# A change to a kernel

A Trainium2 kernel in raw Bass. Each change is traced through the code before it is run; then its result is given, and at the end why.

## The inputs

From the reference program:

~~~python
D_MODEL = 1024
BATCH = 1
SEQ = 512
DEPTH = 1
DEC_BATCH = 8
DEC_SEQ = 4
PAST_LEN = 4096
PAGE_SIZE = 128
MIX_WIDTH = D_MODEL
HGRN_WIDTH = MIX_WIDTH // 2
HGRN_HEADS = 4
HGRN_HEAD_DIM = HGRN_WIDTH // HGRN_HEADS
HGRN_KEY_DIM = 128
HGRN_KEY_WIDTH = HGRN_HEADS * HGRN_KEY_DIM
CONV_DIM = MIX_WIDTH - HGRN_WIDTH
CONV_GROUPS = 8
CONV_K = 3
IN_SIZES = [HGRN_KEY_WIDTH, HGRN_KEY_WIDTH, HGRN_WIDTH, HGRN_WIDTH,
            CONV_DIM, CONV_DIM, CONV_DIM]
N_IN = sum(IN_SIZES)
N_EXPERTS = 16
N_EXPERT_GROUPS = 4
EXPERTS_PER_GROUP = N_EXPERTS // N_EXPERT_GROUPS
TOP_K = 2
EXPERT_FF = 512
CHUNK = 64
ALPHA = (2 * DEPTH) ** 0.25
BETA = (8 * DEPTH) ** -0.25
LN_EPS = 1e-5
RMS_EPS = 1e-6
kernel_name = "hgrn2_shortconv_parallel_moe_decoder_step"
_drawn_inputs = setup_inputs
def setup_inputs(seed: int = 0) -> dict:
    key = jax.random.key(seed)
    ks = jax.random.split(key, 20)
    nrm = jax.random.normal
    f32 = jnp.float32
    return {
        "x_prompt": nrm(ks[0], (BATCH, SEQ, D_MODEL), f32),
        "x_sample": nrm(ks[1], (DEC_BATCH, DEC_SEQ, D_MODEL), f32),
        "state_hgrn": 0.5 * nrm(ks[2], (DEPTH, DEC_BATCH, HGRN_HEADS, HGRN_KEY_DIM, HGRN_HEAD_DIM), f32),
        "state_conv": nrm(ks[3], (DEPTH, DEC_BATCH, CONV_K - 1, CONV_DIM), f32),
        "w_in": nrm(ks[4], (DEPTH, D_MODEL, N_IN), f32) * D_MODEL ** -0.5,
        "w_out": nrm(ks[5], (DEPTH, MIX_WIDTH, D_MODEL), f32) * (MIX_WIDTH ** -0.5 * BETA),
        "lower_bounds": nrm(ks[6], (DEPTH, HGRN_KEY_WIDTH), f32),
        "hgrn_norm_g": 1.0 + 0.02 * nrm(ks[7], (DEPTH, HGRN_WIDTH), f32),
        "conv_w": nrm(ks[8], (DEPTH, CONV_K, CONV_DIM), f32) * CONV_K ** -0.5,
        "conv_norm_g": 1.0 + 0.02 * nrm(ks[9], (DEPTH, CONV_DIM), f32),
        "ln1_g": 1.0 + 0.02 * nrm(ks[10], (DEPTH, D_MODEL), f32),
        "ln1_b": 0.02 * nrm(ks[11], (DEPTH, D_MODEL), f32),
        "ln2_g": 1.0 + 0.02 * nrm(ks[12], (DEPTH, D_MODEL), f32),
        "ln2_b": 0.02 * nrm(ks[13], (DEPTH, D_MODEL), f32),
        "w_router": nrm(ks[14], (D_MODEL, N_EXPERTS), f32) * D_MODEL ** -0.5,
        "router_bias": 0.01 * nrm(ks[15], (N_EXPERTS,), f32),
        "w_gate": nrm(ks[16], (DEPTH, N_EXPERTS, D_MODEL, EXPERT_FF), f32) * D_MODEL ** -0.5,
        "w_up": nrm(ks[17], (DEPTH, N_EXPERTS, D_MODEL, EXPERT_FF), f32) * D_MODEL ** -0.5,
        "w_down": nrm(ks[18], (DEPTH, N_EXPERTS, EXPERT_FF, D_MODEL), f32) * (EXPERT_FF ** -0.5 * BETA),
    }
def setup_inputs(seed=0):
    import zlib
    import numpy as np
    out = dict(_drawn_inputs(seed))
    spreads = {}
    factors = {'ln2_g': 8.329, 'ln2_b': 7.927, 'router_bias': 3.388, 'hgrn_norm_g': 4.1}
    for name, (base, spread) in spreads.items():
        noise = np.random.default_rng([zlib.crc32(name.encode()), seed]).standard_normal(out[name].shape)
        drawn = base * np.exp(spread * noise) if base else spread * noise
        out[name] = __import__('jax').numpy.asarray(drawn.astype(out[name].dtype))
    for name, factor in factors.items():
        out[name] = (out[name] * factor).astype(out[name].dtype)
    return out
~~~

## The kernel

This version passes the check below. Parts that the changes do not touch are left out, as marked.

~~~python
from contextlib import ExitStack
import numpy as np
import concourse.bass as bass
from concourse import mybir
F32 = mybir.dt.float32
F32R = mybir.dt.float32r
U8 = mybir.dt.uint8
I32 = mybir.dt.int32
BF16 = mybir.dt.bfloat16
U32 = mybir.dt.uint32
ALU = mybir.AluOpType
ACT = mybir.ActivationFunctionType
AX = mybir.AxisListType.X
P = 128
D = 1024
KT = D // P
SEQ, DB, DS = 512, 8, 4
NS = DB * DS
T = SEQ + NS
HT = T // 2
NTT = (T + P - 1) // P
H = 4
NC = SEQ // P
LEVELS = 7
SLEVELS = 2
CW = 256
N_IN = 3584
NCH = N_IN // CW
NWO = D // CW
UW = 2 + SEQ + DB * (2 + DS)
E, TOPG, FF = 16, 4, 512
NRAW = 8
RING = 4
NOV = 8
NBLK = E + NOV
ALPHA = float(2 ** 0.25)
LN_EPS, RMS_EPS = 1e-5, 1e-6
ORDER = [("f", 2), ("f", 3), ("q", 0), ("q", 1), ("v", 4), ("v", 5), ("gc", 10), ("gc", 11),
# ... lines 39 to 46 left out
BY_DVE = ("cx", "gb")
# ... lines 48 to 57 stand in the diff
    c[:, C_ID:C_ID + P] = np.eye(P)
# ... lines 59 to 63 left out
    c[:, C_RST:C_RST + T] = np.where(t < SEQ, t % P != 0, (t - SEQ) % DS != 0)
# ... lines 65 to 70 stand in the diff
    s[:, SM_VAL:SM_VAL + NTT] = (np.arange(NTT)[None, :] * P + p[:, None]) < T
# ... lines 72 to 79 left out
def build(nc, a):
    ctx = ExitStack()
    def sem(name):
        return ctx.enter_context(nc.semaphore(name))
    with ctx:
        x1_dram = nc.dram_tensor("x1_by_token", (T, D), F32, kind="Internal").ap()
        yg_dram = nc.dram_tensor("y_by_slot", (NBLK * P, D), F32, kind="Internal").ap()
        FW = 35472
        FA = ctx.enter_context(nc.sbuf_tensor("FA", [P, FW], F32))
        RA = ctx.enter_context(nc.sbuf_tensor("RA", [P, 68 * 256], F32R))
        masks = ctx.enter_context(nc.sbuf_tensor("masks", [P, LEVELS * P], U8))
        itab = ctx.enter_context(nc.sbuf_tensor("itab", [P, 16], I32))
        ids = ctx.enter_context(nc.sbuf_tensor("ids", [P, NBLK], I32))
        slot_i = ctx.enter_context(nc.sbuf_tensor("slot_i", [P, 2 * NTT], I32))
        bank = [ctx.enter_context(nc.psum_tensor(f"bank{i}", [P, 512], F32)) for i in range(8)]
        def fa(off, n):
            return FA[:, off:off + n]
        const = fa(0, C_N)
        ident, tri = const[:, C_ID:C_ID + P], const[:, C_TRI:C_TRI + P]
        ones = const[:, C_ONE:C_ONE + P]
# ... lines 100 to 106 stand in the diff
        s0_decay = fa(o_small + 88 + H * NC, DB * H)
        rt = fa(o_small + 136, 464)
        assert o_small + 600 <= 2048
        K = 256
# ... lines 111 to 120 left out
        Z0 = Q0 + 3 * H * T
        z = heads(Z0)
        yc = heads(Z0)
        E0 = Z0 + H * T
# ... lines 125 to 128 left out
        U0 = AT0 + H * NC * P + H * NS
# ... lines 130 to 145 left out
        xr = fa(E0, NTT * D).rearrange("p (t n) -> p t n", t=NTT)
# ... lines 147 to 158 left out
        xg = [fa(56 * K, D), fa(60 * K, D)]
# ... lines 160 to 171 stand in the diff
        s_id, s_w0, s_h0, s_l0 = sem("ident_in"), sem("w0_first_half_in"), sem("hi_first_half"), sem("lo_first_half")
# ... lines 173 to 179 left out
        s_zero, s_fill = sem("zero_tile"), sem("slots_filled")
        s_abs, s_lnf, s_b = sem("abs_z"), sem("ln1p"), sem("b_ready")
        s_d, s_e, s_z, s_p, s_pc = sem("exponent"), sem("decay"), sem("decayed_qk"), sem("pairs"), sem("pairs_used")
        s_ps = sem("sample_pairs_used")
# ... lines 184 to 190 stand in the diff
        s_csq, s_cms, s_crt, s_crc, s_cbc = (sem("conv_squares"), sem("conv_mean_square"), sem("conv_root"),
                                             sem("conv_reciprocal"), sem("conv_scale_spread"))
        s_cf, s_ch, s_cl = sem("conv_row_f32"), sem("conv_row_hi"), sem("conv_row_lo")
        s_hg, s_sg = sem("o_gain_in"), sem("silu_g_scaled")
        s_qm = sem("q_masked")
        s_osq, s_red, s_ort, s_on, s_ot, s_oh_, s_ol = (sem("o_squares"), sem("o_mean_square"), sem("o_root"), sem("o_normed"),
                                                       sem("o_transposed"), sem("o_hi"), sem("o_lo"))
        s_xr, s_lnp, s_lnp2, s_wr = sem("residual_in"), sem("ln1_params_in"), sem("ln2_params_in"), sem("router_in")
        s_xr0 = sem("residual_zeroed")
        s_w, s_wc = sem("mix_out"), sem("mix_added")
# ... lines 201 to 206 left out
        m_raw = [sem(f"moe_raw_in{i}") for i in range(NRAW)]
        m_xg = [sem(f"moe_x_in{i}") for i in range(2)]
        m_t, m_th, m_tl = sem("moe_x_transposed"), sem("moe_xT_hi"), sem("moe_xT_lo")
        m_hi, m_lo, m_use = sem("moe_hi"), sem("moe_lo"), sem("moe_chunk_used")
        m_sg, m_h, m_ht, m_hh, m_hl = sem("moe_silu"), sem("moe_h"), sem("moe_h_transposed"), sem("moe_hT_hi"), sem("moe_hT_lo")
# ... lines 212 to 218 stand in the diff
# ... lines 219 to 242 left out
        def x_place(m):
            n = P if m % NTT < 4 else NS
            c0 = P if m == 2 * NTT - 1 else 0
            return bank[x_bank(m)][:, c0:c0 + 4 * n]
        def sum_banks(tt):
# ... lines 248 to 259 stand in the diff
        ra = lambda i: rt[:, 88 + i * NE:88 + (i + 1) * NE]
        t3 = lambda v: v.rearrange("p (t e) -> p t e", t=NTT)
        t4 = lambda v: v.rearrange("p (x e) -> p x e", e=TOPG)
        r_l, r_p, r_o1, r_o2 = ra(0), ra(1), ra(2), ra(3)
# ... lines 264 to 269 stand in the diff
            return bank[((7, 4, 5, 0, 3), (6, 7, 4, 5, 0))[half][tt]]
# ... lines 271 to 289 left out
        def count_of(bi, j):
            if isinstance(bi, int) and bi == 0:
                return {0: 1, 1: 2, 4: 3, 5: 4}[j]
            if isinstance(bi, int) and bi == E:
                return 6 * E - 2 + j - 1
            return 6 * bi + j - 1
# ... lines 296 to 318 left out
        def _(sp):
# ... lines 320 to 360 left out
            sp.wait_ge(s_o, NTT)
            sp.wait_ge(s_xr0, 1)
            sp.dma_start(xr[:, 0:4, :], a["x_prompt"][0].rearrange("(t p) n -> p t n", p=P)).then_inc(s_xr, 16)
# ... lines 364 to 370 stand in the diff
            sp.dma_start(a["out_hgrn_sample"][0].rearrange("b h k v -> k b h v"), s0).then_inc(s_sto, 16)
            for i, name in ((2, "ln2_g"), (3, "ln2_b")):
                sp.dma_start(ln[:, i, :], a[name].broadcast_to([P, D])).then_inc(s_lnp2, 16)
# ... lines 374 to 380 left out
            def load(n, src):
                slot, _ = raw_place(n)
# ... lines 383 to 396 stand in the diff
            load(1, source(1, 0, None))
# ... lines 398 to 400 left out
            for tt in range(NTT):
# ... lines 402 to 421 stand in the diff
                        with sp.If(v < n_over):
                            e = sp.value_load(itab[0:1, bass.ds(v + 1, 1)], min_val=0, max_val=E - 1)
                            for o, j in enumerate(OV_ORDER):
                                sp.wait_ge(m_lo, 6 * E + 6 * v + o + 1 - NRAW)
# ... lines 426 to 440 left out
        def _(pool):
# ... lines 442 to 450 stand in the diff
# ... lines 451 to 500 left out
            def store(bi, par):
                pool.wait_ge(m_ya, bi + 1)
                pool.wait_ge(m_yd, bi + 1)
                pool.dma_start(y_slot[bi], ysb[par]).then_inc(m_st[par], 16)
            def step(bi, par):
                pool.wait_ge(m_t, bi)
# ... lines 507 to 518 stand in the diff
                for v in range(NOV):
# ... lines 520 to 538 stand in the diff
            def link(ins):
                chain[0] += 1
                ins.then_inc(s_ac, 1)
                act.wait_ge(s_ac, chain[0])
# ... lines 543 to 590 left out
            for o in range(NCH + 1):
# ... lines 592 to 619 left out
                if o == NCH:
                    for g in range(2):
                        act.wait_ge(s_cms, g + 1)
                        nc.scalar.activation(r_conv[:, g * HT:(g + 1) * HT], bank[6 + g][0:8, 0:HT], ACT.Sqrt,
                                             bias=eps_rms[0:8, :], scale=1.0 / 64).then_inc(s_crt, 1)
            evacuate(NCH - 1)
# ... lines 626 to 631 stand in the diff
                rows = P if tt < 4 else NS
                act.wait_ge(s_o, i + 1)
# ... lines 634 to 644 stand in the diff
# ... lines 645 to 701 left out
            def y_half(bi, par):
                act.wait_ge(m_use, down_count(bi))
                if not (isinstance(bi, int) and bi < 2):
                    act.wait_ge(m_st[par], store_count(bi, par))
                nc.scalar.activation(ysb[par][:, 0:512], bank[5][:, :], ACT.Copy).then_inc(m_ya, 1)
            def step(bi, par, s=None, i=0):
                first, last = isinstance(bi, int) and bi == 0, isinstance(bi, int) and bi == E - 1
                after = None if s is None else s + 1
                if not first:
                    mhi(bi, 2, s, i)
                    h_hi(bi - 1)
                    mhi(bi, 3, s, i)
                if not first:
                    mhi(bi, 4, s, i)
                    silu(bi)
                mhi(bi, 5, s, i)
                if first:
                    silu(bi)
                if not last:
                    mhi(bi + 1, 0, after, i)
                if last:
                    mhi(E, 2)
                if not first:
                    y_half(bi - 1, 1 - par)
                if not last:
                    x_hi(bi + 1, 1 - par)
# ... lines 728 to 734 stand in the diff
                    step(RING * i + s, s % 2, s, i)
# ... lines 736 to 741 left out
            with act.If(0 < n_over):
                with act.Fori(0, NOV // RING) as i:
                    for r in range(RING):
                        v, par = RING * i + r, r % 2
                        with act.If(v < n_over):
                            x_hi(E + v, par)
                            for s in range(6):
# ... lines 749 to 753 left out
                                nc.scalar.activation(split[s % 3][0], raw[place], ACT.Copy).then_inc(m_hi, 1)
                                if s == 3:
                                    act.wait_ge(m_use, 6 * E + 6 * v + 2)
# ... lines 757 to 770 stand in the diff
        @block.vector
        def _(dve):
            tt_, ts_, stt = nc.vector.tensor_tensor, nc.vector.tensor_scalar, nc.vector.scalar_tensor_tensor
            chain = [0]
            def link(ins):
                chain[0] += 1
                ins.then_inc(s_dv, 1)
# ... lines 778 to 783 stand in the diff
# ... lines 784 to 900 left out
            for c in range(NC):
# ... lines 902 to 905 left out
                else:
                    dve.wait_ge(s_st, c)
                    for h in range(H):
                        last = stt(state[:, c, h, :], state[:, c - 1, h, :], p_decay[:, h, c:c + 1], pb[:, h * P:(h + 1) * P],
                                   ALU.mult, ALU.add)
# ... lines 911 to 922 stand in the diff
# ... lines 923 to 925 left out
                nc.vector.tensor_reduce(ss[0:rows, 4 * i:4 * i + 4], o_sq[i % 2][0:rows, :].rearrange("p (h v) -> p h v", h=H),
                                        AX, ALU.add).then_inc(s_red, 1)
# ... lines 928 to 943 left out
            def ln_out(tt):
# ... lines 945 to 947 left out
                stt(xr[:, tt, :], xr[:, tt, :], rt[:, tt:tt + 1], ln[:, 1, :], ALU.mult, ALU.add).then_inc(s_x1, 1)
            def add_mix(half, tt):
                rows = P if tt < 4 else NS
                n = NTT * half + tt + 1
# ... lines 952 to 958 stand in the diff
# ... lines 959 to 989 left out
            base, nb, before, over = rb(360, NE), rb(440, 32), rb(472, E), rb(504, NE)
            more = rb(664, 4 * E).rearrange("p (e j) -> p e j", e=E)
# ... lines 992 to 997 stand in the diff
# ... lines 998 to 1010 left out
            link(tt_(pv[:, :, 5:6], p4[:, :, 1:2], p4[:, :, 2:3], ALU.add))
# ... lines 1012 to 1031 stand in the diff
            link(nc.vector.reciprocal(tf[:, 8:8 + NTT], tf[:, 8:8 + NTT]))
# ... lines 1033 to 1037 left out
            link(tt_(more, cnt.unsqueeze(2).broadcast_to([P, E, 4]), full, ALU.is_gt))
# ... lines 1039 to 1046 stand in the diff
            both = rt[:, 88 + 2 * NE:88 + 4 * NE].rearrange("p (n x) -> p n x", n=2)
# ... lines 1048 to 1065 left out
            def overflow_table():
# ... lines 1067 to 1071 left out
# ... lines 1072 to 1077 stand in the diff
                tt_(sl[1], raw[n], f(sl[0]), ALU.subtract).then_inc(m_lo, 1)
            def mlo(bi, j, s=None, i=0):
                place, _ = raw_place(count_of(bi if s is None else s, j) - 1, i)
                dve.wait_ge(m_hi, count_of(bi, j))
                sl = split[split_slot(bi, j)]
                tt_(sl[1], raw[place], f(sl[0]), ALU.subtract).then_inc(m_lo, 1)
            def x_lo(bi, par):
                for c in range(2):
                    dve.wait_ge(m_th, 2 * bi + c + 1)
                    tt_(xgT[par][1][:, 4 * c:4 * c + 4, :], bank[c][:, :].rearrange("p (k t) -> p k t", k=4),
                        f(xgT[par][0][:, 4 * c:4 * c + 4, :]), ALU.subtract).then_inc(m_tl, 1)
# ... lines 1089 to 1092 left out
            def y_half(bi, par):
                dve.wait_ge(m_use, down_count(bi))
                if not (isinstance(bi, int) and bi < 2):
                    dve.wait_ge(m_st[par], store_count(bi, par))
                nc.vector.tensor_copy(ysb[par][:, 512:D], bank[6][:, :]).then_inc(m_yd, 1)
# ... lines 1098 to 1103 left out
            def step(bi, par, s=None, i=0):
                first, last = isinstance(bi, int) and bi == 0, isinstance(bi, int) and bi == E - 1
                after = None if s is None else s + 1
                if not first:
                    mlo(bi, 2, s, i)
                    h_lo(bi - 1)
                    mlo(bi, 3, s, i)
                if not first:
                    mlo(bi, 4, s, i)
                mlo(bi, 5, s, i)
                if not last:
                    mlo(bi + 1, 0, after, i)
                if last:
                    mlo(E, 2)
                if not first:
                    y_half(bi - 1, 1 - par)
                if not last:
                    x_lo(bi + 1, 1 - par)
                if first:
                    hidden(bi)
                if not last:
                    mlo(bi + 1, 1, after, i)
                if not first:
                    hidden(bi)
# ... lines 1128 to 1135 stand in the diff
            with dve.Fori(0, (E - 4) // RING) as i:
                for s in range(3, 3 + RING):
                    step(RING * i + s, s % 2, s, i)
# ... lines 1139 to 1147 stand in the diff
                        v, par = RING * i + r, r % 2
                        with dve.If(v < n_over):
                            x_lo(E + v, par)
                            for s in range(6):
# ... lines 1152 to 1154 left out
                                tt_(split[s % 3][1], raw[raw_place(6 * E + 6 * r + s)[0]], f(split[s % 3][0]), ALU.subtract).then_inc(m_lo, 1)
                                if s == 3:
                                    dve.wait_ge(m_ht, E + v)
                                    dve.wait_ge(m_use, 6 * E + 6 * v + 4)
# ... lines 1159 to 1172 stand in the diff
                sums = [bank[i][0:rows, :] for i in sum_banks(tt)]
                out = xr[0:rows, tt, :]
                dve.wait_ge(s_sum, tt + 1)
# ... lines 1176 to 1191 left out
        def _(pe):
# ... lines 1193 to 1367 left out
            def mix(half, conv, tt):
                c = 2 * half + (0 if conv else 1)
# ... lines 1370 to 1375 stand in the diff
                                  start=(conv and kt == 0 and i == 0), stop=(not conv and kt == 3 and i == 2))
                last.then_inc(s_w, 1)
            def sample_updates(h):
                pe.wait_ge(s_vm, h + 1)
                for g in range(2):
                    if h:
# ... lines 1382 to 1388 stand in the diff
# ... lines 1389 to 1391 left out
            pe.wait_ge(s_ol, 1)
# ... lines 1393 to 1499 left out
            def step(bi, par):
                first, last = isinstance(bi, int) and bi == 0, isinstance(bi, int) and bi == E - 1
                pe.wait_ge(m_tl, 2 * bi + 2)
                if not first:
                    pe.wait_ge(m_sg, bi)
                gate_up(bank[2], par, split_slot(bi, 0), 0, count_of(bi, 0))
                if not first:
                    h_turn(bi - 1)
                gate_up(bank[2], par, split_slot(bi, 1), 1, count_of(bi, 1))
                if not first:
                    down_ready(bi - 1)
                    down(2, 0, count_of(bi, 2))
                    down(0, 1, count_of(bi, 3))
                if not last:
# ... lines 1514 to 1523 stand in the diff
# ... lines 1524 to 1531 left out
            with pe.If(0 < n_over):
                with pe.Fori(0, NOV // 2) as i:
                    for par in range(2):
                        v = 2 * i + par
                        with pe.If(v < n_over):
# ... lines 1537 to 1547 left out
# ... lines 1548 to 1573 stand in the diff
# ... lines 1574 to 1589 left out
~~~

## The check

Each version is built for the chip and then run in the instruction-level simulator with its race detector on. The run must end, and the outputs must be finite and agree with the reference within bounds. A version can fail by a data race, a semaphore race, a deadlock, NaN or inf, wrong values, a read of memory that it has not written, or a refusal by the build. The simulator fills memory that was never written with NaN and refuses most reads of bytes that still belong to an earlier tile.

## Change 1, to the kernel above

~~~diff
--- before.py
+++ after.py
@@ -48,10 +48,12 @@
 FIRST_LEVEL_STEP = 5
 LAST_UNITS = [(True, 0), (True, 1), (False, 0), (False, 1), (True, 2), (False, 2), (True, 3), (False, 3), (True, 4), (False, 4)]
 C_ID, C_TRI, C_ONE, C_SEL, C_RST, C_SM = 0, 128, 256, 384, 416, 416 + T
-C_QM = C_SM + 90
+C_QM = C_SM + 96
 C_IO = C_QM + DB * NS
 C_N = C_IO + P
-SM_E16, SM_G4, SM_VAL, SM_SEQ, SM_TOK, SM_BLK = 0, 16, 20, 25, 33, 38
+SM_E16, SM_G4, SM_VAL, SM_SEQ, SM_TOK, SM_BLK, SM_POS, SM_LEFT = 0, 16, 20, 25, 33, 38, 64, 80
+def expert_at(s, i=0):
+    return 4 * (s % 4) + s // 4 + i
 def constants():
     p = np.arange(P)
     c = np.zeros((P, C_N), np.float32)
@@ -65,6 +67,9 @@
     s = c[:, C_SM:]
     s[:, SM_E16:SM_E16 + E] = E - np.arange(E)
     s[:, SM_BLK:SM_BLK + NBLK + 1] = P * np.arange(NBLK + 1)
+    for pos in range(E):
+        s[:, SM_POS + expert_at(pos)] = P * pos
+        s[:, SM_LEFT + expert_at(pos)] = E - pos
     s[:, SM_TOK:SM_TOK + NTT] = np.arange(NTT)[None, :] * P + p[:, None]
     c[:, C_IO:C_IO + P] = np.arange(P)[None, :]
     s[:, SM_G4:SM_G4 + TOPG] = TOPG - np.arange(TOPG)
@@ -100,7 +105,7 @@
         groups = const[:, C_SEL:C_SEL + 32].rearrange("p (j g) -> p j g", j=4)
         reset = const[:, C_RST:C_RST + T]
         groups_t = const[0:8, C_RST:C_RST + 4 * P].rearrange("p (j c) -> p j c", j=4)
-        small = const[:, C_SM:C_SM + 90]
+        small = const[:, C_SM:C_SM + 96]
         o_small = C_N
         params = fa(o_small, 88)
         p_decay = fa(o_small + 88, H * NC).rearrange("p (h c) -> p h c", h=H)
@@ -160,12 +165,17 @@
         wr = fa(Z0, KT * E).rearrange("p (k e) -> p k e", k=KT)
         silu_g, hbuf = fa(64 * K, 512), fa(66 * K, 512)
         ysb = [fa(U0, D), fa(U0 + D, D)]
-        diag = fa(Z0, (1 + 2 * NTT) * P).rearrange("p (i r) -> p i r", i=1 + 2 * NTT)
+        y_a01 = fa(Z0, 2 * D).rearrange("p (t n) -> p t n", t=2)
+        G0 = E0 + NTT * D
+        g_tok = fa(G0, NTT * P).rearrange("p (t r) -> p t r", t=NTT)
+        g_last = fa(G0 + NTT * P, T)
+        assert G0 + NTT * P + T <= U0
         y_a, y_b = fa(8 * K, NTT * D).rearrange("p (t n) -> p t n", t=NTT), \
             fa(28 * K, NTT * D).rearrange("p (t n) -> p t n", t=NTT)
         split = [[RA[:, (8 * (2 * s + w)) * K:(8 * (2 * s + w) + 8) * K] for w in range(2)] for s in range(3)]
         xT = [RA[:, 32 * K + w * KT * T:32 * K + (w + 1) * KT * T].rearrange("p (k t) -> p k t", k=KT)
               for w in range(2)]
+        x_tail = RA[:, 66 * K:68 * K].rearrange("p (k t) -> p k t", k=KT)
         xgT = [[RA[:, (48 + 8 * par + 4 * w) * K:(52 + 8 * par + 4 * w) * K].rearrange("p (k t) -> p k t", k=KT)
                 for w in range(2)] for par in range(2)]
         hT = [RA[:, (64 + 2 * w) * K:(66 + 2 * w) * K].rearrange("p (k t) -> p k t", k=4) for w in range(2)]
@@ -184,7 +194,7 @@
         s_qx, s_kx = sem("q_decayed"), sem("k_decayed")
         s_cb, s_cbt, s_cbo, s_cbs = sem("conv_tail"), sem("conv_tail_t"), sem("conv_tail_out"), sem("conv_state_stored")
         s_kt, s_ktc = sem("k_transposed"), sem("k_token_major")
-        s_su, s_st, s_o, s_oc = sem("state_update"), sem("state_ready"), sem("o_made"), sem("o_copied")
+        s_su, s_st, s_o = sem("state_update"), sem("state_ready"), sem("o_made")
         s_vm, s_sus, s_s0n, s_sto = sem("v_masked"), sem("sample_update"), sem("sample_state"), sem("sample_states_stored")
         s_stp = sem("prompt_state_stored")
         s_selt, s_sel = sem("groups_transposed"), sem("groups_t_ready")
@@ -212,7 +222,12 @@
         m_ya, m_yd = sem("moe_y_act"), sem("moe_y_dve")
         m_st = [sem(f"moe_y_stored{i}") for i in range(2)]
         s_ga = [[sem(f"rows_gathered{i}_{n}") for n in range(2)] for i in range(NTT)]
-        s_diag, s_sum, s_fvar, s_fstd, s_fg = (sem("gate_diagonals"), sem("final_sum"), sem("final_var"), sem("final_std"),
+        s_st14 = sem("moe_y_of_block_14_stored")
+        s_sort, s_gtt, s_gc = sem("slots_in_order"), sem("last_gates_transposed"), sem("last_gates_copied")
+        s_scaled = sem("term_scaled_by_pool")
+        s_bs = sem("second_term_scaled")
+        s_xa, s_xbd, s_xbp = sem("first_term_added"), sem("second_term_by_dve"), sem("second_term_by_pool")
+        s_sum, s_fvar, s_fstd, s_fg = (sem("final_sum"), sem("final_var"), sem("final_std"),
                                                sem("final_scaled"))
         s_fr, s_fs, s_yp, s_y1, s_out = (sem("final_reciprocal"), sem("final_normed"), sem("final_out_by_pool"),
                                          sem("final_out_by_dve"), sem("out_stored"))
@@ -248,12 +263,18 @@
             return ((0, 1), (2, 3), (4, 7), (5, 6), (0, 1))[tt]
         def chunk_weights(s, w):
             return split[s][w].rearrange("p (k n) -> p k n", k=KT)
+        def rows_of(tt):
+            return P if tt < 4 else NS
+        def y_of(tt, n):
+            if n == 0:
+                return y_a01[:, tt, :] if tt < 2 else y_a[0:rows_of(tt), tt - 2, :]
+            return y_b[0:rows_of(tt), tt, :]
         def tok(tt):
             return slice(tt * P, min((tt + 1) * P, T))
         NP_LEVELS = (LEVELS + 1) * H
         OV_ORDER = (0, 1, 4, 5, 2, 3)
         mv1 = rt[:, 8:8 + 2 * NTT].rearrange("p (t s) -> p t s", s=2)
-        eps_rms, eps_ln = rt[:, 20:21], rt[:, 21:22]
+        eps_rms, eps_ln, eps_out = rt[:, 20:21], rt[:, 21:22], rt[:, 22:23]
         shift = rt[:, 128:128 + NTT]
         stats = rt[:, 24:24 + 12 * NTT].rearrange("p (t s) -> p t s", t=NTT)
         NE = NTT * E
@@ -264,6 +285,7 @@
         R0 = Z0 + KT * E
         rb = lambda i, n: fa(R0 + i, n)
         gw = rt[:, 408:418]
+        gs_lo, gs_hi = rt[:, 418:423], rt[:, 423:428]
         def o_bank(tt):
             return bank[6] if tt == NTT - 1 else bank[tt]
         def w_bank(half, tt):
@@ -364,7 +386,7 @@
             sp.dma_start(xr[0:NS, 4, :], a["x_sample"].rearrange("b t n -> (b t) n")).then_inc(s_xr, 16)
             for i, name in enumerate(("ln1_g", "ln1_b")):
                 sp.dma_start(ln[:, i, :], a[name].broadcast_to([P, D])).then_inc(s_lnp, 16)
-            sp.wait_ge(s_cl, 4)
+            sp.wait_ge(s_cl, 5)
             sp.dma_start(wr, a["w_router"].rearrange("(k p) e -> p k e", p=P)).then_inc(s_wr, 16)
             sp.dma_start(rt[:, 448:464], a["router_bias"].unsqueeze(0).broadcast_to([P, E])).then_inc(s_wr, 16)
             sp.wait_ge(s_s0n, 2 * H)
@@ -383,14 +405,14 @@
                 sp.dma_start(raw[slot], src).then_inc(m_raw[slot], 16)
             def source(j, e, ep):
                 return gu_src(0, e, j) if j < 2 else d_src(ep, j - 2) if j < 4 else gu_src(1, e, j - 4)
-            def moe_loads(bi, s, chunks=range(6)):
+            def moe_loads(bi, s, chunks=range(6), i=0):
                 for j in chunks:
                     sp.wait_ge(m_lo, count_of(bi, j) - NRAW)
-                    load(count_of(s, j) - 1, source(j, bi, bi - 1))
+                    load(count_of(s, j) - 1, source(j, expert_at(s, i), expert_at(s - 1, i)))
             sp.wait_ge(s_sto, 16)
             load(3, source(5, 0, None))
-            load(4, source(0, 1, 0))
-            load(5, source(1, 1, 0))
+            load(4, source(0, expert_at(1), 0))
+            load(5, source(1, expert_at(1), 0))
             sp.wait_ge(s_lo, NCH + NWO - 2)
             load(0, source(0, 0, None))
             sp.wait_ge(s_lo, NCH + NWO - 1)
@@ -402,20 +424,28 @@
                 sp.wait_ge(s_x1, tt + 1)
                 rows = P if tt < 4 else NS
                 sp.dma_start(x1_dram[tt * P:tt * P + rows, :], xr[0:rows, tt, :]).then_inc(s_x1s, 16)
-            load(6, source(2, 1, 0))
+            load(6, source(2, expert_at(1), 0))
             moe_loads(1, 1, (4, 5))
             moe_loads(2, 2, (0,))
             sp.wait_ge(m_t, 1)
-            load(7, source(3, 1, 0))
+            load(7, source(3, expert_at(1), 0))
             moe_loads(2, 2, range(1, 6))
             with sp.Fori(0, (E - 4) // RING) as i:
                 for s in range(3, 3 + RING):
-                    moe_loads(RING * i + s, s)
+                    moe_loads(RING * i + s, s, i=i)
             moe_loads(E - 1, E - 1)
             moe_loads(E, E, (2, 3))
+            for tt in range(NTT):
+                sp.wait_ge(s_ga[tt][0], 16)
+            sp.wait_ge(m_ya, E - 1)
+            sp.wait_ge(m_yd, E - 1)
+            sp.dma_start(yg_dram.rearrange("(b p) n -> b p n", p=P)[E - 2], ysb[0]).then_inc(s_st14, 16)
             sp.wait_ge(s_slot, 3)
             n_over = sp.value_load(itab[0:1, 0:1], min_val=0, max_val=NOV)
             with sp.If(0 < n_over):
+                sp.wait_ge(s_xa, NTT)
+                for tt in range(NTT):
+                    sp.wait_ge(s_ga[tt][1], 16)
                 with sp.Fori(0, NOV // RING) as i:
                     for r in range(RING):
                         v = RING * i + r
@@ -442,9 +472,9 @@
             nc.gpsimd.memset(fa(32 * K, D), 0.0).then_inc(s_zero, 1)
             pool.wait_ge(s_zero, 1)
             pool.wait_ge(s_xl, 2 * NTT)
-            fill_src = fa(32 * K, D).unsqueeze(1).broadcast_to([P, NOV, D])
+            fill_src = fa(32 * K, D).unsqueeze(1).broadcast_to([P, NOV + 2, D])
             pool.wait_ge(s_lo, 2)
-            pool.dma_start(yg_dram[E * P:NBLK * P, :].rearrange("(b p) n -> p b n", p=P), fill_src).then_inc(s_fill, 16)
+            pool.dma_start(yg_dram[(E - 2) * P:NBLK * P, :].rearrange("(b p) n -> p b n", p=P), fill_src).then_inc(s_fill, 16)
             def exponents(l):
                 L, n = 1 << l, T if l < SLEVELS else SEQ
                 if l >= 2:
@@ -507,12 +537,36 @@
                 if bi < E - 1:
                     gather(bi + 1, 1 - par)
                 store(bi - 2, par)
-            for bi in range(2, E):
+            def gather_rows(tt, n):
+                pool.indirect_dma_start(
+                    out=y_of(tt, n), out_offset=None, in_=yg_dram,
+                    in_offset=bass.IndirectOffsetOnAxis(ap=slot_i[0:rows_of(tt), 5 * n + tt:5 * n + tt + 1].bitcast(U32), axis=0)).then_inc(s_ga[tt][n], 16)
+            def add_first(tt, again):
+                pool.wait_ge(s_ga[tt][0], 32 if again else 16)
+                rows = rows_of(tt)
+                nc.gpsimd.tensor_scalar(y_of(tt, 0), y_of(tt, 0), gs_lo[0:rows, tt:tt + 1], None, ALU.mult).then_inc(s_scaled, 1)
+                pool.wait_ge(s_scaled, (NTT if again else 0) + tt + 1)
+                nc.gpsimd.tensor_tensor(y_of(tt, 0), y_of(tt, 0), xr[0:rows, tt, :], ALU.add).then_inc(s_xa, 1)
+            for bi in range(2, E - 1):
                 step(bi, bi % 2)
-            store(E - 2, 0)
-            store(E - 1, 1)
-            for par in range(2):
-                pool.wait_ge(m_st[par], 16 * (E // 2))
+            pool.wait_ge(s_sort, 1)
+            pool.wait_ge(m_st[0], 16 * (E // 2 - 1))
+            pool.wait_ge(m_st[1], 16 * (E // 2 - 2))
+            for tt in range(2):
+                gather_rows(tt, 0)
+            for tt in range(2):
+                add_first(tt, False)
+            step(E - 1, 1)
+            pool.wait_ge(m_st[1], 16 * (E // 2 - 1))
+            for tt in range(2, NTT):
+                pool.wait_ge(m_lo, 6 * E - NRAW + tt // 2)
+                gather_rows(tt, 0)
+            for tt in range(2, NTT):
+                add_first(tt, False)
+            pool.wait_ge(s_st14, 16)
+            pool.wait_ge(m_lo, 6 * E - NRAW + 5)
+            for tt in range(NTT):
+                gather_rows(tt, 1)
             pool.wait_ge(s_slot, 3)
             n_over = pool.value_load(itab[0:1, 0:1], min_val=0, max_val=NOV)
             with pool.If(0 < n_over):
@@ -520,19 +574,24 @@
                     with pool.If(v < n_over):
                         pool.wait_ge(m_t, E + v)
                         gather(E + v, v % 2)
-                        store(E + v, v % 2)
-                        pool.wait_ge(m_st[v % 2], 16 * (E // 2) + 16 * (v // 2 + 1))
-            for tt in range(NTT):
-                rows = NS if tt == NTT - 1 else P
-                for n, dst in enumerate((y_a, y_b)):
-                    pool.indirect_dma_start(
-                        out=dst[0:rows, tt, :], out_offset=None, in_=yg_dram,
-                        in_offset=bass.IndirectOffsetOnAxis(ap=slot_i[0:rows, 5 * n + tt:5 * n + tt + 1].bitcast(U32), axis=0)).then_inc(s_ga[tt][n], 16)
+                        store(E + v, 0)
+                        pool.wait_ge(m_st[0], 16 * (E // 2 + v))
+                pool.wait_ge(s_xa, NTT)
+                for tt in range(NTT):
+                    pool.wait_ge(s_ga[tt][1], 16)
+                for tt in range(NTT):
+                    gather_rows(tt, 0)
+                    gather_rows(tt, 1)
+                for tt in range(NTT):
+                    add_first(tt, True)
+                for tt in range(NTT):
+                    pool.wait_ge(s_ga[tt][1], 32)
+            for tt in range(2, NTT):
+                pool.wait_ge(s_bs, tt - 1)
+                nc.gpsimd.tensor_tensor(y_of(tt, 1), y_of(tt, 1), y_of(tt, 0), ALU.add).then_inc(s_xbp, 1)
             for tt in range(NTT - 1):
                 pool.wait_ge(s_fs, tt + 1)
                 nc.gpsimd.tensor_tensor(xr[:, tt, :], xr[:, tt, :], ln[:, 3, :], ALU.add).then_inc(s_yp, 1)
-            for par in range(2):
-                pool.wait_ge(m_st[par], 16 * (E // 2))
         @block.scalar
         def _(act):
             chain = [0]
@@ -626,6 +685,7 @@
             for j in range(4):
                 act.wait_ge(s_cf, 2 * j + 2)
                 nc.scalar.activation(xT[0][:, 4 + j, :], yc[:, j, :], ACT.Copy).then_inc(s_ch, 1)
+            nc.scalar.activation(x_tail[:, 4:8, 0:NS], yc[:, :, SEQ:T], ACT.Copy).then_inc(s_ch, 1)
             hi(NCH + 1)
             def o_squares(i):
                 tt = i
@@ -634,11 +694,13 @@
                 if i >= 2:
                     act.wait_ge(s_red, i - 1)
                 nc.scalar.activation(o_sq[i % 2][0:rows, :], o_bank(tt)[0:rows, :], ACT.Square).then_inc(s_osq, 1)
+            def o_place(i, w):
+                return xT[w][:, 0:4, tok(i)] if i < 4 else x_tail[:, 0:4, NS * w:NS * w + NS]
             def o_hi(i):
                 tt = i
                 rows = P if tt < 4 else NS
                 act.wait_ge(s_ot, i + 1)
-                nc.scalar.activation(xT[0][:, 0:4, tok(tt)], o_bank(tt)[:, 0:4 * rows].rearrange("p (h t) -> p h t", h=H),
+                nc.scalar.activation(o_place(i, 0), o_bank(tt)[:, 0:4 * rows].rearrange("p (h t) -> p h t", h=H),
                                      ACT.Copy).then_inc(s_oh_, 1)
             o_squares(0)
             for i in range(NTT):
@@ -728,7 +790,11 @@
                     mhi(bi + 1, 1, after, i)
             x_hi(0, 0)
             step(0, 0)
+            act.wait_ge(s_gtt, 1)
+            nc.scalar.activation(g_last[:, 0:SEQ], bank[7][:, :], ACT.Copy).then_inc(s_gc, 1)
             step(1, 1)
+            act.wait_ge(s_gtt, 2)
+            nc.scalar.activation(g_last[:, SEQ:T], bank[7][:, 0:NS], ACT.Copy).then_inc(s_gc, 1)
             step(2, 0)
             with act.Fori(0, (E - 4) // RING) as i:
                 for s in range(3, 3 + RING):
@@ -757,14 +823,20 @@
                                     act.wait_ge(m_h, E + v)
                                     nc.scalar.activation(silu_g, bank[2][:, :], ACT.Silu).then_inc(m_sg, 1)
                             act.wait_ge(m_use, 6 * E + 6 * v + 6)
-                            act.wait_ge(m_st[par], 16 * (E // 2 + r // 2) + 8 * RING * i)
-                            nc.scalar.activation(ysb[par][:, 0:512], bank[5][:, :], ACT.Copy).then_inc(m_ya, 1)
+                            act.wait_ge(s_st14, 16)
+                            act.wait_ge(m_st[0], 16 * (E // 2 - 1 + r) + 16 * RING * i)
+                            nc.scalar.activation(ysb[0][:, 0:512], bank[5][:, :], ACT.Copy).then_inc(m_ya, 1)
+                for tt in range(2, NTT):
+                    act.wait_ge(s_ga[tt][1], 32)
             nc.scalar.activation(shift[:, 0:1], eps_ln, ACT.Sqrt)
+            for tt in range(2, NTT):
+                act.wait_ge(s_ga[tt][1], 16)
+                nc.scalar.activation(y_of(tt, 1), y_of(tt, 1), ACT.Copy, scale=gs_hi[0:rows_of(tt), tt:tt + 1]).then_inc(s_bs, 1)
             for tt in range(NTT):
                 rows = P if tt < 4 else NS
                 act.wait_ge(s_fvar, tt + 1)
                 nc.scalar.activation(rt[0:rows, tt:tt + 1], mv1[0:rows, tt, 1:2], ACT.Sqrt,
-                                     bias=eps_ln[0:rows, :]).then_inc(s_fstd, 1)
+                                     bias=eps_out[0:rows, :]).then_inc(s_fstd, 1)
                 if tt < NTT - 1:
                     act.wait_ge(s_fr, tt + 1)
                     nc.scalar.activation(xr[:, tt, :], xr[:, tt, :], ACT.Copy, scale=rt[:, tt:tt + 1]).then_inc(s_fs, 1)
@@ -778,6 +850,7 @@
                 dve.wait_ge(s_dv, chain[0])
             f = lambda r: r.bitcast(F32)
             nc.vector.memset(eps_rms, RMS_EPS)
+            nc.vector.memset(eps_out, LN_EPS / ALPHA ** 2)
             link(nc.vector.memset(eps_ln, LN_EPS))
             def x_lo_front(hf):
                 for tt in range(NTT):
@@ -911,12 +984,16 @@
                     last.then_inc(s_st, 1)
                 dve.wait_ge(s_ch, c + 1)
                 tt_(xT[1][:, 4 + c, :], yc[:, c, :], f(xT[0][:, 4 + c, :]), ALU.subtract).then_inc(s_cl, 1)
+            dve.wait_ge(s_ch, 5)
+            tt_(x_tail[:, 4:8, NS:2 * NS], yc[:, :, SEQ:T], f(x_tail[:, 4:8, 0:NS]), ALU.subtract).then_inc(s_cl, 1)
+            def o_place(i, w):
+                return xT[w][:, 0:4, tok(i)] if i < 4 else x_tail[:, 0:4, NS * w:NS * w + NS]
             def o_lo(i):
                 tt = i
                 rows = P if tt < 4 else NS
                 dve.wait_ge(s_oh_, i + 1)
-                tt_(xT[1][:, 0:4, tok(tt)], o_bank(tt)[:, 0:4 * rows].rearrange("p (h t) -> p h t", h=H),
-                    f(xT[0][:, 0:4, tok(tt)]), ALU.subtract).then_inc(s_ol, 1)
+                tt_(o_place(i, 1), o_bank(tt)[:, 0:4 * rows].rearrange("p (h t) -> p h t", h=H),
+                    f(o_place(i, 0)), ALU.subtract).then_inc(s_ol, 1)
             dve.wait_ge(s_sg, 2)
             for i, tt in enumerate(range(NTT)):
                 rows = P if tt < 4 else NS
@@ -952,7 +1029,11 @@
                 cols = slice(512 * half, 512 * half + 512)
                 dve.wait_ge(s_w, mix_unit(half, False, tt))
                 dst = xr[0:rows, tt, cols]
-                stt(dst, dst, ALPHA, w_bank(half, tt)[0:rows, :], ALU.mult, ALU.add).then_inc(s_wc, 1)
+                if tt < NTT - 1:
+                    stt(dst, dst, ALPHA, w_bank(half, tt)[0:rows, :], ALU.mult, ALU.add).then_inc(s_wc, 1)
+                else:
+                    link(stt(dst, dst, ALPHA, w_bank(half, tt)[0:NS, :], ALU.mult, ALU.add))
+                    tt_(dst, dst, w_bank(half, tt)[NS:2 * NS, :], ALU.add).then_inc(s_wc, 1)
                 dve.wait_ge(s_wc, n)
                 nc.vector.bn_stats(stats[:, tt, 6 * half:6 * half + 6], xr[:, tt, cols]).then_inc(s_dv, 1)
                 chain[0] += 1
@@ -992,6 +1073,7 @@
             rank, tmp = rb(264, NE), rb(728, E)
             prod = fa(B0 + 1024, 2 * NE)
             slot_f, tf, blk = rb(584, 2 * NTT), rb(600, 16), rb(616, 2 * NTT)
+            top1, top2, swap, sort_a, sort_b = rb(632, NTT), rb(640, NTT), rb(648, NTT), rb(744, 2 * NTT), rb(760, 2 * NTT)
             bc = lambda v, n: v.unsqueeze(2).broadcast_to([P, v.shape[1], n])
             dve.wait_ge(s_wr, 32)
             nc.vector.memset(nb[:, 0:1], 0.0)
@@ -1012,20 +1094,20 @@
             g3 = lambda v: v.rearrange("p (t g) -> p t g", t=NTT)
             link(nc.vector.tensor_reduce(gs, pv, AX, ALU.max))
             link(nc.vector.tensor_reduce(gm, g3(gs), AX, ALU.max))
-            def first_max(out, vals, mxv, order, n):
+            def first_max(out, vals, mxv, order, n, top):
                 link(tt_(out, vals, bc(mxv, n), ALU.is_equal))
                 link(tt_(out, out, order.unsqueeze(1).broadcast_to([P, NTT, n]), ALU.mult))
-                link(nc.vector.tensor_reduce(tf[:, 0:NTT], out, AX, ALU.max))
-                link(tt_(out, out, bc(tf[:, 0:NTT], n), ALU.is_equal))
-            first_max(g3(g1), g3(gs), gm, small[:, SM_G4:SM_G4 + TOPG], TOPG)
+                link(nc.vector.tensor_reduce(top, out, AX, ALU.max))
+                link(tt_(out, out, bc(top, n), ALU.is_equal))
+            first_max(g3(g1), g3(gs), gm, small[:, SM_G4:SM_G4 + TOPG], TOPG, tf[:, 0:NTT])
             gmask = g1.unsqueeze(2).broadcast_to([P, NTT * TOPG, TOPG])
             eo = small[:, SM_E16:SM_E16 + E]
             link(tt_(t4(pm), p4, gmask, ALU.mult))
             link(nc.vector.tensor_reduce(m1, t3(pm), AX, ALU.max))
-            first_max(t3(r_o1), t3(pm), m1, eo, E)
+            first_max(t3(r_o1), t3(pm), m1, eo, E, top1)
             link(stt(pm, r_o1, -4.0, pm, ALU.mult, ALU.add))
             link(nc.vector.tensor_reduce(m2, t3(pm), AX, ALU.max))
-            first_max(t3(r_o2), t3(pm), m2, eo, E)
+            first_max(t3(r_o2), t3(pm), m2, eo, E, top2)
             tt_(choice[:, 0:4 * E], r_o1[:, 0:4 * E], r_o2[:, 0:4 * E], ALU.add)
             tt_(choice[0:NS, 4 * E:NE], r_o1[0:NS, 4 * E:NE], r_o2[0:NS, 4 * E:NE], ALU.add).then_inc(s_oh, 1)
             link(tt_(tf[:, 8:8 + NTT], m1, m2, ALU.add))
@@ -1039,8 +1121,8 @@
             link(nc.vector.tensor_reduce(nb[:, 1:1 + E], more, AX, ALU.add))
             link(nc.vector.tensor_tensor_scan(before, ones[:, 0:E], nb[:, 0:E], 0.0, ALU.mult, ALU.add))
             tt_(t3(base), in_tile.rearrange("p (t e) -> p t e", t=NTT),
-                small[:, SM_BLK:SM_BLK + E].unsqueeze(1).broadcast_to([P, NTT, E]), ALU.add)
-            link(stt(tmp, before, -1.0, eo, ALU.add, ALU.add))
+                small[:, SM_POS:SM_POS + E].unsqueeze(1).broadcast_to([P, NTT, E]), ALU.add)
+            link(stt(tmp, before, -1.0, small[:, SM_LEFT:SM_LEFT + E], ALU.add, ALU.add))
             link(stt(t3(over), in_tile.rearrange("p (t e) -> p t e", t=NTT), float(P),
                      tmp.unsqueeze(1).broadcast_to([P, NTT, E]), ALU.is_ge, ALU.mult))
             link(stt(rank, over, float(P), base, ALU.mult, ALU.add))
@@ -1072,6 +1154,23 @@
                 link(ts_(tf[:, 1:1 + NOV], tf[:, 1:1 + NOV], float(E - 1), None, ALU.min))
                 nc.vector.tensor_copy(itab[:, 0:1 + NOV], tf[:, 0:1 + NOV]).then_inc(s_slot, 3)
                 dve.wait_ge(s_slot, 3)
+            def order_slots():
+                link(tt_(swap, top1, top2, ALU.is_lt))
+                swap2 = swap.unsqueeze(1).broadcast_to([P, 2, NTT])
+                pairs_of = lambda v: v.rearrange("p (n t) -> p n t", n=2)
+                for vals, lo_, hi_, scale in ((gw, gs_lo, gs_hi, 1.0 / ALPHA), (slot_f, slot_i[:, 0:NTT], blk[:, 0:NTT], 1.0)):
+                    link(tt_(pairs_of(sort_a), pairs_of(vals), swap2, ALU.mult))
+                    link(tt_(sort_b, vals, sort_a, ALU.subtract))
+                    link(tt_(sort_b[:, 0:NTT], sort_b[:, 0:NTT], sort_a[:, NTT:2 * NTT], ALU.add))
+                    link(tt_(sort_b[:, NTT:2 * NTT], sort_b[:, NTT:2 * NTT], sort_a[:, 0:NTT], ALU.add))
+                    ts_(lo_, sort_b[:, 0:NTT], scale, None, ALU.mult)
+                    link(ts_(hi_, sort_b[:, NTT:2 * NTT], scale, None, ALU.mult))
+                nc.vector.tensor_copy(slot_i[:, NTT:2 * NTT], blk[:, 0:NTT]).then_inc(s_sort, 1)
+                link(ts_(blk[:, NTT:2 * NTT], blk[:, 0:NTT], float((E - 1) * P), None, ALU.subtract))
+                for tt in range(NTT):
+                    last = ts_(g_tok[:, tt, :], const[:, C_IO:C_IO + P], blk[:, NTT + tt:NTT + tt + 1], gs_hi[:, tt:tt + 1],
+                               ALU.is_equal, ALU.mult)
+                last.then_inc(s_sort, 1)
             def first_lo(n):
                 dve.wait_ge(m_hi, n + 1)
                 sl = split[split_slot(0, (0, 1, 4)[n])]
@@ -1128,8 +1227,9 @@
             first_lo(0)
             first_lo(1)
             first_lo(2)
+            x_lo(0, 0)
             overflow_table()
-            x_lo(0, 0)
+            order_slots()
             step(0, 0)
             step(1, 1)
             step(2, 0)
@@ -1139,9 +1239,9 @@
             step(E - 1, 1)
             h_lo(E - 1)
             mlo(E, 3)
-            y_half(E - 1, 1)
             dve.wait_ge(s_slot, 3)
             n_over = dve.value_load(itab[0:1, 0:1], min_val=0, max_val=NOV)
+            y_half(E - 1, 1)
             with dve.If(0 < n_over):
                 with dve.Fori(0, NOV // RING) as i:
                     for r in range(RING):
@@ -1159,14 +1259,16 @@
                                     dve.wait_ge(m_sg, E + v + 1)
                                     tt_(hbuf, silu_g, bank[3][:, :], ALU.mult).then_inc(m_h, 1)
                             dve.wait_ge(m_use, 6 * E + 6 * v + 6)
-                            dve.wait_ge(m_st[par], 16 * (E // 2 + r // 2) + 8 * RING * i)
-                            nc.vector.tensor_copy(ysb[par][:, 512:D], bank[6][:, :]).then_inc(m_yd, 1)
-            ts_(diag[:, 0, :], ident, ALPHA, None, ALU.mult).then_inc(s_diag, 1)
-            for tt in range(NTT):
-                rows = P if tt < 4 else NS
-                for n in range(2):
-                    ts_(diag[0:rows, 1 + 2 * tt + n, 0:rows], ident[0:rows, 0:rows],
-                        gw[0:rows, n * NTT + tt:n * NTT + tt + 1], None, ALU.mult).then_inc(s_diag, 1)
+                            dve.wait_ge(s_st14, 16)
+                            dve.wait_ge(m_st[0], 16 * (E // 2 - 1 + r) + 16 * RING * i)
+                            nc.vector.tensor_copy(ysb[0][:, 512:D], bank[6][:, :]).then_inc(m_yd, 1)
+                for tt in range(2):
+                    dve.wait_ge(s_ga[tt][1], 32)
+                dve.wait_ge(s_xa, 2 * NTT)
+            for tt in range(2):
+                dve.wait_ge(s_ga[tt][1], 16)
+                dve.wait_ge(s_xa, tt + 1)
+                stt(y_of(tt, 1), y_of(tt, 1), gs_hi[:, tt:tt + 1], y_of(tt, 0), ALU.mult, ALU.add).then_inc(s_xbd, 1)
             dve.wait_ge(s_lnp2, 32)
             for tt in range(NTT):
                 rows = P if tt < 4 else NS
@@ -1370,6 +1472,17 @@
                 pe.wait_ge(s_lo, NCH + c + 1)
                 wh, wl = [split[(NCH + c) % 2][w].rearrange("p (k n) -> p k n", k=4) for w in range(2)]
                 rows, k0 = P if tt < 4 else NS, 4 if conv else 0
+                if tt == NTT - 1:
+                    to = w_bank(half, tt)
+                    for kt in range(4):
+                        first, end = conv and kt == 0, not conv and kt == 3
+                        if not end:
+                            mm(to[0:2 * NS, :], x_tail[:, k0 + kt, :], wh[:, kt, :], start=first, stop=False)
+                        last = mm(to[0:NS, :], x_tail[:, k0 + kt, 0:NS], wl[:, kt, :], start=False, stop=False)
+                        if end:
+                            last = mm(to[0:2 * NS, :], x_tail[:, k0 + kt, :], wh[:, kt, :], start=False, stop=True)
+                    last.then_inc(s_w, 1)
+                    return
                 for kt in range(4):
                     for i, (x_, w_) in enumerate(((0, wh), (0, wl), (1, wh))):
                         last = mm(w_bank(half, tt)[0:rows, :], xT[x_][:, k0 + kt, tok(tt)], w_[:, kt, :],
@@ -1382,7 +1495,7 @@
                         pe.wait_ge(s_s0n, 2 * h + g - 1)
                     mm(bank[1 + g][:, :], k_tok_s[0:NS, h, :], v_msk[0:NS, 4 * g:4 * g + 4, :],
                        start=True, stop=True).then_inc(s_sus, 1)
-            pe.wait_ge(s_cl, 4)
+            pe.wait_ge(s_cl, 5)
             pe.wait_ge(s_st, NC)
             mix(0, True, 0)
             turn_o(3)
@@ -1514,10 +1627,19 @@
                     x_turn(bi + 1, 1 - par)
                 gate_up(bank[3], par, split_slot(bi, 4), 0, count_of(bi, 4))
                 gate_up(bank[3], par, split_slot(bi, 5), 1, count_of(bi, 5))
+            def turn_gates(tiles):
+                for tt in tiles:
+                    rows, c0 = P if tt < 4 else NS, (tt % 4) * P
+                    last = tr(bank[7][:, c0:c0 + rows], g_tok[0:rows, tt, :], ident[0:rows, 0:rows])
+                last.then_inc(s_gtt, 1)
             keep_clock(28)
             x_turn(0, 0)
             step(0, 0)
+            pe.wait_ge(s_sort, 2)
+            turn_gates(range(4))
             step(1, 1)
+            pe.wait_ge(s_gc, 1)
+            turn_gates((4,))
             step(2, 0)
             with pe.Fori(0, (E - 4) // 2) as i:
                 step(2 * i + 3, 1)
@@ -1548,26 +1670,22 @@
                             down(2, 1, base + 6)
                             pe.wait_ge(m_ya, E + v + 1)
                             pe.wait_ge(m_yd, E + v + 1)
-            def weigh(tt, d, src, first, last):
-                rows = P if tt < 4 else NS
-                for g, i in enumerate(sum_banks(tt)):
-                    ins = mm(bank[i][0:rows, :], diag[0:rows, d, 0:rows], src[0:rows, tt, 512 * g:512 * g + 512],
-                             start=first, stop=last)
-                return ins
-            pe.wait_ge(s_diag, 1)
-            for tt in range(3):
-                weigh(tt, 0, xr, True, False)
+            pe.wait_ge(s_gc, 2)
             pe.wait_ge(m_ya, E)
             pe.wait_ge(m_yd, E)
-            weigh(3, 0, xr, True, False)
-            pe.wait_ge(s_diag, 1 + 2 * NTT)
             for tt in range(NTT):
+                rows = P if tt < 4 else NS
                 if tt == 4:
                     pe.wait_ge(s_fg, 1)
-                    weigh(4, 0, xr, True, False)
-                for n, y in enumerate((y_a, y_b)):
-                    pe.wait_ge(s_ga[tt][n], 16)
-                    last = weigh(tt, 1 + 2 * tt + n, y, False, n == 1)
+                for g, i in enumerate(sum_banks(tt)):
+                    mm(bank[i][0:rows, :], g_last[:, tok(tt)], ysb[1][:, 512 * g:512 * g + 512], start=True, stop=False)
+                if tt < 2:
+                    pe.wait_ge(s_xbd, tt + 1)
+                else:
+                    pe.wait_ge(s_xbp, tt - 1)
+                for g, i in enumerate(sum_banks(tt)):
+                    last = mm(bank[i][0:rows, :], ident[0:rows, 0:rows], y_of(tt, 1)[:, 512 * g:512 * g + 512],
+                              start=False, stop=True)
                 last.then_inc(s_sum, 1)
 _INS = ["x_prompt", "x_sample", "state_hgrn", "state_conv", "w_in", "w_out", "hgrn_norm_g", "conv_w", "conv_norm_g",
         "ln1_g", "ln1_b", "ln2_g", "ln2_b", "w_router", "router_bias", "w_gate", "w_up", "w_down"]
~~~

### Trace

1. Hunks, in order:
- Constants: `small` grows to 96 columns; `SM_POS`, `SM_LEFT`, `expert_at` are added.
- SBUF views: `y_a01` at `Z0`, `g_tok` and `g_last` after `xr`, `x_tail` at RA 66K..68K; `diag` is removed.
- New semaphores: `s_st14`, `s_sort`, `s_gtt`, `s_gc`, `s_scaled`, `s_bs`, `s_xa`, `s_xbd`, `s_xbp`.
- `y_of`, `eps_out`, `gs_lo`/`gs_hi` in `rt[418:428]`.
- SP: `s_cl` wait 5, permuted experts, store of block 14, new waits before the overflow loads.
- Pool: fill from block `E - 2`, early gathers, `add_first`, overflow stores through `ysb[0]`, final adds.
- ACT: `x_tail` copies, bank 7 into `g_last`, scaling by `gs_hi`.
- DVE: `x_tail` low part, folded `add_mix`, `top1`/`top2`, `order_slots`, second-term `stt`.
- PE: packed sample `mix`, `turn_gates` into bank 7, new final sum.

2. Does the permutation agree on SP and DVE? `expert_at(4i+s)` is `4*(s%4) + s//4 + i`, which equals `expert_at(s, i)`. For i=0, s=3 it gives 12; i=1, s=4 gives 2; i=2, s=6 gives 11 (block 14). `moe_loads(E, E, (2, 3))` uses `expert_at(15)` = 15 for the down weights. The slot is `in_tile + 128*pos + over*128*(before - 1 + E - pos)`, so `pos` cancels for overflow rows.

3. Which blocks hold first terms? `swap` is `top1 < top2`, so the lower expert index goes to `gs_lo` and `slot_i[:, 0:5]`. Both experts lie in one group g; expert 4g+j sits at position 4j+g, and the lower one has j ≤ 2, hence block ≤ 11 or an overflow block. Second terms in block 15 gather zeros from the fill and are supplied by `g_last` times `ysb[1]`.

4. `x_tail`: `xT` ends at 32K + 2·8·544 words = 66K, and `x_tail` holds 512 words as 8 × 64. ACT writes columns 0:32 after `s_cf` ≥ 8 (fifth `s_ch`); DVE waits `s_ch` 5 and gives the fifth `s_cl`, which PE and SP await. The first matmul starts partitions 0:64, the rest accumulate, and the last stops on 0:64. The fold `tt_(dst, dst, w_bank(...)[NS:2 * NS, :])` has one SBUF and one PSUM input and follows a `link`. PE's `s_ol` wait for tile 4 is left out.

5. `order_slots` scratch: `top1`..`swap` occupy 632..653, between `blk` (to 626) and `more` (664); `sort_a`/`sort_b` begin at 744, where `tmp` ends. `y_a01` later overwrites this area while pool waits only `s_sort` 1. Can it hit the `g_tok` reads of `blk`? PE waits `s_sort` 2 before step 1, its `m_use` feeds `y_half`, the stores and `m_st[0]` ≥ 112, which the gather awaits. `s_gtt`/`s_gc` alternate 1, 1, 2, 2.

6. Store counts: pool steps 2..14 store blocks 0..12. Parity 0 has seven stores (112), parity 1 has six (96), matching both waits. `step(E - 1, 1)` stores block 13 and brings `m_st[1]` to 112. In overflow, readers wait 16·(7+v) before rewriting `ysb[0]` and pool waits 16·(8+v): v=0 gives 112/128, v=7 gives 224/240. SP's wait on `s_ga[tt][0]` follows all its loads ahead of the overflow branch, and `m_lo` 89, 90, 93 need only those loads, so no cycle forms.

7. What does `yg_dram` hold at `gather_rows(0, 0)` and `gather_rows(1, 0)`? Their source is `in_=yg_dram`, the whole tensor. Blocks 0..12 are stored and blocks 14..23 are filled by `yg_dram[(E - 2) * P:NBLK * P, :]`. Block 13, rows 1664..1791, is written only by `store(bi - 2, par)` in `step(E - 1, 1)`, which stands after both gathers and both `add_first` calls. It is unwritten DRAM, NaN in the simulator, on every schedule.

8. Does that matter when no index points there? By step 3 the indexed rows are all written. The Trainium skill does not say how the source of a gather is examined. The code gives evidence: the old fill covered overflow blocks that a token addresses only after their store, the new fill covers block 14 that no index reaches before `s_st14`, and SP delays the block 14 store behind all first gathers although none indexes it. Each line has a purpose only if the gather counts as a read of the whole source. Under that reading the source of the first gather contains 128 × 1024 NaN words. The gathers for tt = 2..4 come after `m_st[1]` ≥ 112 and see a complete tensor.

9. Pool's final adds: `tensor_tensor(y_of(tt, 1), y_of(tt, 1), y_of(tt, 0), ALU.add)` reads what `add_first` wrote with `.then_inc(s_xa, 1)`. For tt = 2, 3 a later `s_scaled` wait stands between. For tt = 4 the add is the last of its pass. Pool afterwards waits `s_st14` (SP saw only `s_ga[tt][0]`, `m_ya`, `m_yd`), `m_lo`, `s_slot` and `s_bs` (ACT saw only `s_ga[tt][1]`). `pool.wait_ge(s_xa, NTT)` lies inside the overflow branch and precedes the second pass. The Trainium skill, "GPSIMD Engine Reference", states that completion gates only waiters on the semaphore and does not hold back the next Pool instruction; its warning concerns partitions of another core, and here the partitions are the same. The read after write on `y_a[0:32, 2, :]` has no semaphore, a likely race report late in the run.

10. Remaining places: DVE's `stt` for tt = 0, 1 waits `s_ga[tt][1]` and `s_xa`; PE waits `s_xbd`/`s_xbp`, `s_gc` 2, `m_ya`/`m_yd` 16. The sum is `xr` plus gates over `ALPHA`, and `eps_out` = `LN_EPS / ALPHA ** 2` keeps the norm equal. `raw_place` is left out, so the `m_lo` waits guarding `y_a` and `y_b` cannot be checked in bytes.

11. Weighing: the unwritten block 13 is present on every schedule and is met at the first early gather, well before the unguarded Pool read of step 9. It fails only if the whole source is examined, which the fills indicate. The forecast is NaN met in the source of `gather_rows(0, 0)`, with a report as an unwritten read or the race of step 9 as the alternatives.

Verdict before the run: it produces NaN or inf (chance of passing: 12 in 100).

### Result

The version failed with a data race.

~~~text
RaceCondition: Single-core race (core 0)
READ(FA) without proper synchronization with prior op WRITE(FA) which is Pool instruction #81, but this READ is only synchronized with Pool instructions through #80.
Prior Instruction I-823 :  PL TensorTensor wait:S[term_scaled_by_pool]>=5 out=[dt.float32@FA_set+4096:[[35472, 32], [1, 1024]]] in=[dt.float32@FA_set+4096:[[35472, 32], [1, 1024]], dt.float32@FA_set+30208:[[35472, 32], [1, 1024]]] op=AluOpType.add  update:S[first_term_added]++1
Current Instruction I-1017 :  PL TensorTensor wait:S[second_term_scaled]>=3 out=[dt.float32@FA_set+11264:[[35472, 32], [1, 1024]]] in=[dt.float32@FA_set+11264:[[35472, 32], [1, 1024]], dt.float32@FA_set+4096:[[35472, 32], [1, 1024]]] op=AluOpType.add  update:S[second_term_by_pool]++1
~~~

## Trying a fix

Step 9 found this fault. I-823 is `add_first` for tt = 4, Pool instruction #81, writing at FA_set+4096. I-1017, Pool's tt = 4 final add, reads there after `second_term_scaled` >= 3; `term_scaled_by_pool` >= 5 covers only #80. Pool must wait for `s_xa` after each pass, overflow included.

~~~diff
--- before.py
+++ after.py
@@ -585,6 +585,8 @@
                 for tt in range(NTT):
                     add_first(tt, True)
+                pool.wait_ge(s_xa, 2 * NTT)
                 for tt in range(NTT):
                     pool.wait_ge(s_ga[tt][1], 32)
+            pool.wait_ge(s_xa, NTT)
             for tt in range(2, NTT):
                 pool.wait_ge(s_bs, tt - 1)
~~~

The first pass gives `s_xa` exactly five increments and the overflow pass five more, so both waits are reachable. Only earlier Pool adds feed them, so no new cycle forms, and no space changes. The tt = 4 read now follows #81, and `s_xbp` also passes that order to PE and on to DVE. The remaining risk is a later fault in the final sum or the outputs, which this report stopped short of. Chance of passing: 82 in 100.

The patched version passed the check.

The passing check confirms that the wait for five increments closes the reported race; the patched version was not run on a chip. The patch cures the fault and keeps the change whole. It gives up only a possible overlap of the final adds for tt = 2 and 3 with tile 4's first-term add. The wait for `2 * NTT` guards the overflow pass, which likely did not run, so that hunk is not proven. No other printed place needs mending.

## Why change 1 failed

The deciding rule comes from the message: a Pool read is ordered only with Pool instructions whose completion a wait or an explicit drain has covered, and program order on Pool does not count as either. Before the change Pool neither scaled nor added gathered rows. PE summed them, each after its wait on `s_ga`, so no Pool instruction read another's result there.

The message goes further than the Trainium skill, "GPSIMD Engine Reference", which asks for a wait where another core wrote the partitions. Here both instructions use partitions 0 to 31 alike, so harm on a chip is not settled.

The trace in hindsight. Step 9 found the exact pair, "The read after write on `y_a[0:32, 2, :]` has no semaphore", and its counts hold. Step 11 ranked it below a fault that rested on inference.

Step 8 claimed "Each line has a purpose only if the gather counts as a read of the whole source", then assumed that unindexed rows are also checked for NaN. Step 3 had already shown that first terms index only blocks up to 11 or overflow blocks, so no value of block 13 is moved. The delayed store of block 14 suggests ordering at most, not a check of values. Step 11 admitted "It fails only if the whole source is examined" and still forecast it, above a missing wait that was fully printed.

The first run passed both early gathers and stopped at the final add. The patched version still leaves block 13 unwritten at those gathers and passed the check, so the NaN forecast of steps 8 and 11 is refuted; what step 7 says of block 13 holds.

To carry over. When a change chains Pool instructions through one SBUF tile in raw Bass, check that the completion of the last writer of each loop, or of a later Pool compute instruction (not a gather or other DMA), is awaited, or covered by an explicit drain, before the read on every branch, taken or not. Rank such a printed missing wait above a fault that depends on unknown behaviour of the simulator.
